# A change to a kernel

A Trainium2 kernel in Tile for eight cores. Each change is traced through the code before it is run; then its result is given, and at the end why.

## The inputs

From the reference program:

~~~python
D_MODEL = 1024
BATCH = 1
SEQ = 4096
DEPTH = 1
MIX_WIDTH = D_MODEL
GLA_HEADS = 4
GLA_WIDTH = MIX_WIDTH // 2
GLA_DV = GLA_WIDTH // GLA_HEADS
GLA_DK = GLA_DV // 2
GLA_QK = GLA_HEADS * GLA_DK
GLA_GATE_RANK = 16
GLA_GATE_NORM = 16.0
GDN_HEADS = 4
GDN_WIDTH = MIX_WIDTH - GLA_WIDTH
GDN_DK = GDN_WIDTH // GDN_HEADS
GDN_DV = GDN_DK
CONV_WIDTH = 4
CHUNK = 64
LN_EPS = 1e-5
RMS_EPS = 1e-6
ALPHA = (2.0 * DEPTH) ** 0.25
BETA_INIT = (8.0 * DEPTH) ** -0.25
IN_SIZES = (
    GLA_QK,
    GLA_QK,
    GLA_WIDTH,
    GLA_GATE_RANK,
    GLA_WIDTH,
    3 * GDN_WIDTH,
    GDN_HEADS,
    GDN_HEADS,
    GDN_WIDTH,
)
IN_COLS = sum(IN_SIZES)
kernel_name = 'hymba_gla_gdn_deepnorm_adaln'
_first_inputs = setup_float32
_narrow_inputs = setup_float32
~~~

The reference program's inputs, by name, type and shape, before any split over the cores:

~~~text
x: bfloat16 [1, 4096, 1024]
c: bfloat16 [1, 1024]
w_ada: bfloat16 [1, 1024, 3072]
b_ada: bfloat16 [1, 3072]
w_in: bfloat16 [1, 1024, 3608]
gla_w_gate_up: bfloat16 [1, 16, 256]
gla_b_gate: bfloat16 [1, 256]
gla_norm_w: bfloat16 [1, 128]
gdn_conv_w: bfloat16 [1, 4, 1536]
gdn_a_log: bfloat16 [1, 4]
gdn_dt_bias: bfloat16 [1, 4]
gdn_norm_w: bfloat16 [1, 128]
w_out: bfloat16 [1, 1024, 1024]
ln_w: bfloat16 [1, 1024]
ln_b: bfloat16 [1, 1024]
~~~

## The kernel

This version passes the check below. Parts that the changes do not touch are left out, as marked.

~~~python
import numpy as np
import ml_dtypes
from concourse import bass, mybir
from concourse.libnrt import PhysicalAddress, get_dma_mask_from_physical, logical_to_physical_core_id
from concourse.kernels.custom_comms.mesh import tile_mesh_allgather_device, tile_mesh_alltoall_device
BF = mybir.dt.bfloat16
F32 = mybir.dt.float32
AF = mybir.ActivationFunctionType
OP = mybir.AluOpType
GROUPS = [list(range(8))]
ALPHA = 2.0 ** 0.25
MESH = ("core_a", "core_b", "hbm")
LEVELS = (2, 4, 8, 16, 32, 64)
def input_shard_spec():
    return {"w_ada": (None, None, MESH), "b_ada": (None, MESH)}
def _const_table():
    r = np.arange(128)
    p, f = r[:, None], r[None, :]
    eye = (p == f).astype(np.float32)
    cols = [
        ("I", eye),
        ("TRI", (p <= f).astype(np.float32)),
# ... lines 23 to 41 left out
def kernel(tc, ins, outs):
# ... lines 43 to 45 left out
    table_d = nc.inline_tensor(table, name="const_table")
    flags_np = np.ones((8, 128, 1), np.float32)
    flags_np[0] = 0.0
    flags_d = nc.inline_tensor(flags_np, name="halo_flags")
    pid_sp = nc.sync.partition_id()
    from contextlib import ExitStack
    es = ExitStack()
    with es:
        cpool = es.enter_context(tc.sbuf_pool(name="consts", bufs=1))
        wpool = es.enter_context(tc.sbuf_pool(name="weights", bufs=1))
        hp = es.enter_context(tc.sbuf_pool(name="half", bufs=1))
        dp = es.enter_context(tc.sbuf_pool(name="dbl", bufs=2))
        psA = es.enter_context(tc.psum_pool(name="psA", bufs=3))
        drp = es.enter_context(tc.tile_pool(name="drp", bufs=1, space=bass.MemoryType.DRAM))
        psB = es.enter_context(tc.psum_pool(name="psB", bufs=3))
        psC = es.enter_context(tc.psum_pool(name="psC", bufs=2))
        cnt = [0]
        def pa(shape=(128, 512), dt=F32):
            cnt[0] += 1
            return psA.tile(list(shape), dt, name=f"pa{cnt[0]}", tag="mm")
        def pb(shape=(128, 512), dt=F32):
            cnt[0] += 1
            return psB.tile(list(shape), dt, name=f"pb{cnt[0]}", tag="mx")
        def pc_(shape=(128, 512), dt=F32):
            cnt[0] += 1
            return psC.tile(list(shape), dt, name=f"pc{cnt[0]}", tag="mc")
        mm = nc.tensor.matmul
        act = nc.scalar.activation
        V = nc.vector
        G = nc.gpsimd
        I32 = mybir.dt.int32
        def bc(ap2, n):
            return ap2.unsqueeze(1).broadcast_to([128, n, ap2.shape[1]])
        def sb(x):
            return x.unsqueeze(2).broadcast_to([128, 4, 128])
        tiny = cpool.tile([128, 128], BF, name="tiny")
        V.memset(tiny[:], 0.0)
        ct = cpool.tile([128, table.shape[1]], BF, name="ct")
        nc.sync.dma_start(out=tiny[0:8, :], in_=ins["c"][0, :].rearrange("(k p) -> k p", p=128))
        nc.sync.dma_start(out=tiny[8:11, :], in_=ins["b_ada"][0, :].rearrange("(t p) -> t p", p=128))
        nc.scalar.dma_start(out=ct[:, 0:128], in_=table_d[:, 0:128])
        nc.scalar.dma_start(out=tiny[12:60, :], in_=ins["gdn_conv_w"][0].rearrange("j (c p) -> j c p", p=128))
        wada = hp.tile([128, 8, 384], BF, name="wada", tag="scr")
        nc.sync.dma_start(out=wada[:], in_=ins["w_ada"][0].rearrange("(k p) n -> p k n", p=128))
        nc.scalar.dma_start(out=tiny[60:61, :], in_=ins["gla_norm_w"][0:1, :])
        nc.scalar.dma_start(out=tiny[61:62, :], in_=ins["gdn_norm_w"][0:1, :])
        def C(n):
            o, w = offs[n]
            return ct[:, o : o + w]
        I = C("I")
        halo = hp.tile([128, 1024], BF, name="halo", tag="attT0")
        G.memset(halo[:], 0.0)
        xs = []
        def load_x(h):
            xt = cpool.tile([128, 2, 1024], BF, name=f"xt{h}")
            xs.append(xt)
            base = pid_sp * 256 + h * 2048
            nc.sync.dma_start(
                out=xt[:], in_=ins["x"][0, bass.ds(base, 256), :].rearrange("(t p) n -> p t n", p=128)
            )
        load_x(0)
        nc.sync.dma_start(out=ct[:, 128:], in_=table_d[:, 128:])
        for h in range(2):
            hb = (pid_sp * 256 + (h * 2048 + 4093)) % 4096
            nc.sync.dma_start(out=halo[4 * h + 1 : 4 * h + 4, :], in_=ins["x"][0, bass.ds(hb, 3), :])
        win = ins["w_in"][0].rearrange("(k p) n -> p k n", p=128)
        wsm = wpool.tile([128, 8, 128], BF, name="wsm")
        G.memset(wsm[:], 0.0)
        nc.scalar.dma_start(out=wsm[:, :, 0:16], in_=win[:, :, 1024:1040])
        nc.scalar.dma_start(out=wsm[:, :, 32:40], in_=win[:, :, 3088:3096])
        gup = wpool.tile([128, 256], BF, name="gup")
        G.memset(gup[:], 0.0)
        nc.scalar.dma_start(out=gup[0:16, :], in_=ins["gla_w_gate_up"][0])
        nc.scalar.dma_start(out=gup[64:65, :], in_=ins["gla_b_gate"][0:1, :])
        def wload(name, a, n):
            t = wpool.tile([128, 8, n], BF, name=name, tag=name)
            nc.sync.dma_start(out=t[:], in_=win[:, :, a : a + n])
            return t
        flag = cpool.tile([128, 1], F32, name="flag")
        nc.sync.dma_start(out=flag[:], in_=flags_d[bass.ds(pid_sp, 1), :, :].rearrange("a p o -> p (a o)"))
        hd = cpool.tile([128, 8], BF, name="hd")
        nc.scalar.dma_start(out=hd[:, 0:4], in_=ins["gdn_a_log"][0, :].partition_broadcast(128))
        nc.scalar.dma_start(out=hd[:, 4:8], in_=ins["gdn_dt_bias"][0, :].partition_broadcast(128))
        w_k = wload("w_k", 2064, 512)
        w_q = wload("w_q", 1552, 512)
        w_vv = wload("w_vv", 2576, 512)
        w_qkv = [w_q, w_k, w_vv]
        w_gqk = wload("w_gqk", 0, 512)
        w_v = wload("w_v", 512, 512)
        load_x(1)
        w_og = wpool.tile([128, 2, 8, 512], BF, name="w_og", tag="w_og")
        nc.sync.dma_start(out=w_og[:, 0], in_=win[:, :, 1040:1552])
        nc.sync.dma_start(out=w_og[:, 1], in_=win[:, :, 3096:3608])
        wo = wpool.tile([128, 8, 1024], BF, name="wout")
        nc.sync.dma_start(out=wo[:], in_=ins["w_out"][0].rearrange("(k p) n -> p k n", p=128))
        ptn = pb((128, 128), BF)
        nc.tensor.transpose(out=ptn[:], in_=tiny[:], identity=I)
        tinyT = cpool.tile([128, 64], F32, name="tinyT")
        V.tensor_copy(out=tinyT[:], in_=ptn[:, 0:64])
        c_sb = cpool.tile([128, 8], BF, name="c_sb")
        V.tensor_copy(out=c_sb[:], in_=ptn[:, 0:8])
        convf = tinyT[:, 12:60].rearrange("p (j c) -> p j c", j=4)
        pm = pb()
        for t in range(3):
            for k in range(8):
                mm(pm[:, t : t + 1], lhsT=wada[:, k, t * 128 : (t + 1) * 128], rhs=c_sb[:, k : k + 1],
                   start=(k == 0), stop=(k == 7))
        mod_m = cpool.tile([128, 3], F32, name="mod_m")
        V.tensor_tensor(out=mod_m[:], in0=pm[:, 0:3], in1=tinyT[:, 8:11], op=OP.add)
        mod = cpool.tile([128, 8, 3], F32, name="mod")
        tile_mesh_allgather_device(tc, mod[:], mod_m[:], "R p f -> S p R f", replica_groups=GROUPS)
        dg = wpool.tile([128, 12, 4, 128], BF, name="dg", tag="dg")
        def diag(cs):
            for c in cs:
                for j in range(4):
                    V.tensor_scalar(out=dg[:, c, j, :], in0=I, scalar1=convf[:, j, c : c + 1], scalar2=None, op0=OP.mult)
        nwh = cpool.tile([128, 2], F32, name="nwh")
        V.tensor_scalar(out=nwh[:], in0=tinyT[:, 60:62], scalar1=0.5, scalar2=None, op0=OP.mult)
        n1 = {}
        for s in LEVELS[:-1]:
            n1[s] = wpool.tile([128, 8, 128], BF, name=f"n1_{s}")
            G.tensor_copy(out=n1[s][:], in_=bc(I, 8))
        n1[64] = wpool.tile([128, 8, 64], BF, name="n1_64")
        sbd = wpool.tile([128, 2, 2, 2, 128], BF, name="sbd")
        G.memset(sbd[:], 0.0)
        qbd = wpool.tile([128, 2, 2, 256], BF, name="qbd")
        G.memset(qbd[:], 0.0)
        nexpa = cpool.tile([128, 4], F32, name="nexpa")
        act(nexpa[:], hd[:, 0:4], AF.Exp)
        V.tensor_scalar(out=nexpa[:], in0=nexpa[:], scalar1=-1.0, scalar2=None, op0=OP.mult)
        modf = mod[:].rearrange("p r t -> p (r t)")
        sc1 = cpool.tile([128, 8], F32, name="sc1")
        V.tensor_scalar(out=sc1[:], in0=modf[:, 8:16], scalar1=1.0, scalar2=None, op0=OP.add)
        shf = modf[:, 0:8]
        def scale_wout():
            gcol = cpool.tile([128, 8], BF, name="gcol")
            V.tensor_scalar(out=gcol[:], in0=modf[:, 16:24], scalar1=1.0, scalar2=1.0 / ALPHA, op0=OP.add, op1=OP.mult)
            grep_ = hp.tile([128, 1024], BF, name="grep", tag="BK")
            for n in range(2):
                pg = pc_()
                for q in range(4):
                    mm(pg[:, q * 128 : (q + 1) * 128], lhsT=gcol[:, n * 4 + q : n * 4 + q + 1].broadcast_to([128, 128]),
                       rhs=I, start=True, stop=True)
                act(grep_[:, n * 512 : (n + 1) * 512], pg[:], AF.Copy)
                yield
            for k in range(8):
                V.tensor_tensor(out=wo[:, k, :], in0=wo[:, k, :], in1=grep_[:], op=OP.mult)
                yield
        rcnt = [0]
        def rsqrt(dst, x, shape):
            rcnt[0] += 1
            xi = dp.tile([128] + list(shape), F32, name=f"rqx{rcnt[0]}", tag="rqx")
            ya = dp.tile([128] + list(shape), F32, name=f"rqa{rcnt[0]}", tag="rqa")
            yb = dp.tile([128] + list(shape), F32, name=f"rqb{rcnt[0]}", tag="rqb")
            V.tensor_scalar(out=xi[:].bitcast(I32), in0=x.bitcast(I32), scalar1=1, scalar2=None, op0=OP.logical_shift_right)
            V.tensor_scalar(out=ya[:].bitcast(I32), in0=xi[:].bitcast(I32), scalar1=-1, scalar2=0x5F3759DF,
                            op0=OP.mult, op1=OP.add)
            for i in range(3):
                V.tensor_tensor(out=yb[:], in0=ya[:], in1=ya[:], op=OP.mult)
                V.scalar_tensor_tensor(out=yb[:], in0=yb[:], scalar=-0.5, in1=x, op0=OP.mult, op1=OP.mult)
                V.scalar_tensor_tensor(out=(dst if i == 2 else ya[:]), in0=yb[:], scalar=1.5, in1=ya[:],
                                       op0=OP.add, op1=OP.mult)
        st = [dict(), dict()]
        hTs = [hp.tile([128, 8, 260], BF, name=f"hT{h}") for h in range(2)]
        qkvT = hp.tile([128, 12, 256], BF, name="qkvT")
        glaqk = hp.tile([128, 2, 2, 256], BF, name="glaqk")
        def h_transpose(h):
            xt, hT = xs[h], hTs[h]
            for t in range(2):
                px = pa((128, 8, 128), BF)
                for k in range(8):
                    nc.tensor.transpose(out=px[:, k, :], in_=xt[:, t, k * 128 : (k + 1) * 128], identity=I)
                for k in range(8):
                    o = hT[:, k, 4 + t * 128 : 4 + (t + 1) * 128]
                    if k % 2 == 0:
                        V.tensor_scalar(out=o, in0=px[:, k, :], scalar1=sc1[:, k : k + 1], scalar2=shf[:, k : k + 1],
                                        op0=OP.mult, op1=OP.add)
                    else:
                        act(o, px[:, k, :], AF.Identity, bias=shf[:, k : k + 1], scale=sc1[:, k : k + 1])
                yield
            if h == 0:
                ph = pa((128, 8, 8), BF)
                for k in range(8):
                    nc.tensor.transpose(out=ph[:, k, :], in_=halo[:, k * 128 : (k + 1) * 128], identity=I[:, 0:8])
                hh = cpool.tile([128, 8, 8], F32, name="hh")
                V.tensor_tensor(out=hh[:], in0=ph[:], in1=sc1[:].unsqueeze(2).broadcast_to([128, 8, 8]), op=OP.mult)
                V.tensor_tensor(out=hh[:], in0=hh[:], in1=shf.unsqueeze(2).broadcast_to([128, 8, 8]), op=OP.add)
                V.tensor_scalar(out=hT[:, :, 0:4], in0=hh[:, :, 0:4], scalar1=flag[:], scalar2=None, op0=OP.mult)
                V.tensor_copy(out=hTs[1][:, :, 0:4], in_=hh[:, :, 4:8])
                yield
        def qkv_part(h, order):
            hT = hTs[h]
            pend = []
            def conv(c, r0, r1):
                pc = pa((128, 2, 256))
                for e, r in ((0, r0), (1, r1)):
                    for j in range(4):
                        mm(pc[:, e, :], lhsT=dg[:, c + e, j, :], rhs=r[:, 1 + j : 257 + j],
                           start=(j == 0), stop=(j == 3))
                th = dp.tile([128, 2, 256], BF, name=f"th{h}_{c}", tag="th")
                act(th[:], pc[:], AF.Tanh, scale=0.5)
                V.scalar_tensor_tensor(out=qkvT[:, c : c + 2, :], in0=th[:], scalar=1.0, in1=pc[:],
                                       op0=OP.add, op1=OP.mult)
                if c < 8:
                    sq = hp.tile([128, 2, 256], BF, name=f"sq{h}_{c}", tag=f"sq{c}")
                    G.tensor_tensor(out=sq[:], in0=qkvT[:, c : c + 2, :], in1=qkvT[:, c : c + 2, :], op=OP.mult)
                    st[h][f"sq{c}"] = sq
            for c in order:
                raws = []
                for e in range(2):
                    pr = pa((128, 260))
                    w = w_qkv[c // 4]
                    cc = (c + e) % 4
                    for k in range(8):
                        mm(pr[:], lhsT=w[:, k, cc * 128 : (cc + 1) * 128], rhs=hT[:, k, 0:260], start=(k == 0), stop=(k == 7))
                    raw = dp.tile([128, 260], BF, name=f"raw{h}_{c + e}", tag=f"raw{e}")
                    act(raw[:], pr[:], AF.Copy)
                    raws.append(raw)
                    yield
                    if e == 0 and pend:
                        conv(*pend.pop())
                        yield
                pend.append((c, raws[0], raws[1]))
            conv(*pend.pop())
            yield
        def gqk(h):
            S, hT = st[h], hTs[h]
            for i, o in ((1, 256), (0, 0)):
                pt = pa((128, 2, 256))
                for g in range(2):
                    for k in range(8):
                        mm(pt[:, g, :], lhsT=w_gqk[:, k, o + g * 128 : o + (g + 1) * 128], rhs=hT[:, k, 4:260],
                           start=(k == 0), stop=(k == 7))
                    if g == 0:
                        yield
                act(glaqk[:, i], pt[:], AF.Copy)
                yield
        def vproj(h):
            S, hT = st[h], hTs[h]
            if h == 0:
                vt = hp.tile([128, 2, 512], BF, name="vt0")[:]
            else:
                dgl = wpool.tile([128, 12, 4, 128], BF, name="dgl", tag="dg")[:].rearrange("p a b c -> p (a b c)")
                S["dgl"] = dgl
                vt = dgl[:, 0:1024].rearrange("p (a b) -> p a b", a=2)
            S["vt"] = vt
            for t in range(2):
                pv = pa()
                for k in range(8):
                    mm(pv[:], lhsT=hT[:, k, 4 + t * 128 : 4 + (t + 1) * 128], rhs=w_v[:, k, :], start=(k == 0), stop=(k == 7))
                    if k == 3:
                        yield
                act(vt[:, t, :], pv[:], AF.Copy)
                yield
        def ogproj(h):
            S, hT = st[h], hTs[h]
            if h == 0:
                sil = hp.tile([128, 2, 2, 512], BF, name="sil0", tag="sil0")[:]
# ... lines 304 to 306 left out
            for t in range(2):
                for e in range(2):
# ... lines 309 to 314 left out
                    th = dp.tile([128, 512], BF, name=f"tg{h}_{e}_{t}", tag="th")
# ... lines 316 to 318 left out
        def small_gates(h):
# ... lines 320 to 323 left out
            smT = hp.tile([128, 256], BF, name=f"smT{h}", tag="smT")
# ... lines 325 to 332 left out
            scr = hp.tile([128, 6160], BF, name=f"scr{h}", tag="scr")
            pos = [0]
            def carve(shape, dt):
                n = int(np.prod(shape)) * (2 if dt == F32 else 1)
                ap = scr[:, pos[0] : pos[0] + n]
                pos[0] += n
                assert pos[0] <= 6160
                if dt == F32:
                    ap = ap.bitcast(F32)
                if len(shape) > 1:
                    names = "abcd"[: len(shape)]
                    ap = ap.rearrange("p (" + " ".join(names) + ") -> p " + " ".join(names),
                                      **{k: v for k, v in zip(names, shape)})
                return ap
# ... lines 347 to 353 left out
            GT = carve([2, 4, 128], BF)
            S["GT"] = GT
            S["az"] = scr[:, 0:512].rearrange("p (a b c) -> p a b c", a=2, b=2)
            xa = dp.tile([128, 2, 4], F32, name=f"xa{h}", tag="xa")
            V.tensor_tensor(out=xa[:], in0=pab[:, :, 0:4], in1=bc(hd[:, 4:8], 2), op=OP.add)
            tb = dp.tile([128, 2, 4], F32, name=f"tb{h}", tag="tb")
# ... lines 360 to 365 left out
            sp = dp.tile([128, 8], F32, name=f"sp{h}", tag="sp")
            V.scalar_tensor_tensor(out=sp[:], in0=xa[:].rearrange("p t h -> p (t h)"), scalar=0.0, in1=az[:, 512:520],
                                   op0=OP.max, op1=OP.add)
            gb = dp.tile([128, 2, 4], BF, name=f"gb{h}", tag="gb")
            V.tensor_tensor(out=gb[:], in0=sp[:].rearrange("p (t h) -> p t h", t=2), in1=bc(nexpa[:], 2), op=OP.mult)
            gf = gb[:].rearrange("p t h -> p (t h)")
            gf32 = dp.tile([128, 8], F32, name=f"gf32{h}", tag="gf32")
# ... lines 373 to 375 left out
            be = dp.tile([128, 2, 4], F32, name=f"be{h}", tag="be")
# ... lines 377 to 388 left out
            ed = dp.tile([128, 3, 2, 4], F32, name=f"ed{h}", tag="ed")
# ... lines 390 to 392 left out
            for t in range(2):
# ... lines 394 to 397 left out
                L = hp.tile([128, 4, 128], BF, name=f"L{h}{t}", tag=f"L{t}")
# ... lines 399 to 401 left out
            for t in range(2):
# ... lines 403 to 405 left out
                LT = hp.tile([128, 4, 128], BF, name=f"LT{h}{t}", tag=f"LT{t}")
# ... lines 407 to 410 left out
                Et = hp.tile([128, 4, 128], BF, name=f"E{h}{t}", tag=f"E{t}")
# ... lines 412 to 418 left out
            def fl(t):
                return t.rearrange("p g t -> p (g t)")
# ... lines 421 to 424 left out
            dec = hp.tile([128, 2, 2], F32, name=f"dec{h}", tag=f"dec{h}")
# ... lines 426 to 428 left out
        def gla_local(h):
            S = st[h]
            e1, e2, e3, e4 = S["e"]
            V.tensor_tensor(out=e2, in0=glaqk[:, 1], in1=e2, op=OP.mult)
            for g2 in range(2):
                sl = slice(64 * g2, 64 * g2 + 64)
                V.tensor_tensor(out=qbd[sl, :, g2, :], in0=glaqk[sl, 0], in1=e1[sl], op=OP.mult)
            G.tensor_tensor(out=e4, in0=glaqk[:, 1], in1=e4, op=OP.mult)
            if h == 0:
                attT = hp.tile([128, 1024], BF, name="attT0", tag="attT0")[:].rearrange("p (a b c) -> p a b c", a=2, b=4)
                qb = hp.tile([128, 2, 256], BF, name="qb0")[:]
                upd = hp.tile([128, 2, 2, 128], BF, name="upd0")[:]
            else:
                sl1 = S["slot1"]
                attT = sl1[:, 2048:3072].rearrange("p (a b c) -> p a b c", a=2, b=4)
                qb = sl1[:, 3072:3584].rearrange("p (a b) -> p a b", a=2)
                upd = sl1[:, 3584:4096].rearrange("p (a b c) -> p a b c", a=2, b=2)
            G.tensor_tensor(out=qb, in0=glaqk[:, 0], in1=e3, op=OP.mult)
            kp, kd, vt = e2, e4, S["vt"]
            S["attT"], S["qb"], S["upd"] = attT, qb, upd
            yield
            pts = []
            for t in range(2):
                ts = slice(t * 128, (t + 1) * 128)
                pt = pc_((128, 4, 128))
                for g in range(2):
                    mm(pt[:, 2 * g : 2 * g + 2, :], lhsT=kp[:, g, ts], rhs=qbd[:, g, :, ts], start=True, stop=True)
                V.tensor_tensor(out=attT[:, t], in0=pt[:], in1=bc(C("TRI"), 4), op=OP.mult)
            yield
            pkt = pc_((128, 2, 2, 128), BF)
            for t in range(2):
                for g in range(2):
                    nc.tensor.transpose(out=pkt[:, t, g, :], in_=kd[:, g, t * 128 : (t + 1) * 128], identity=I)
            kdT = S["az"]
            act(kdT, pkt[:], AF.Copy)
            yield
            for t in range(2):
                pu = pc_((128, 2, 256))
                for g in range(2):
                    mm(pu[:, g, :], lhsT=kdT[:, t, g, :], rhs=vt[:, t, g * 256 : (g + 1) * 256], start=True, stop=True)
                act(upd[0:64, t], pu[0:64, :, 0:128], AF.Copy)
                act(upd[64:128, t], pu[64:128, :, 128:256], AF.Copy)
            yield
            dec = S["dec"]
            EX = hp.tile([128, 8, 228], BF, name=f"EX{h}", tag="EX")
            S["EX"] = EX
            dd = dp.tile([128, 2], F32, name=f"dd{h}", tag="dd")
            V.tensor_tensor(out=dd[:], in0=dec[:, 0, :], in1=dec[:, 1, :], op=OP.mult)
            V.memset(EX[:, :, 225:228], 0.0)
            for g in range(2):
                V.scalar_tensor_tensor(out=EX[:, 4 * g : 4 * g + 4, 192:224],
                                       in0=upd[:, 0, g, :].rearrange("p (a b) -> p a b", a=4),
                                       scalar=dec[:, 1, g : g + 1],
                                       in1=upd[:, 1, g, :].rearrange("p (a b) -> p a b", a=4), op0=OP.mult, op1=OP.add)
                V.tensor_copy(out=EX[:, 4 * g : 4 * g + 4, 224:225],
                              in_=dd[:, g : g + 1].unsqueeze(1).broadcast_to([128, 4, 1]))
            yield
        GX = hp.tile([128, 2, 8, 128], BF, name="GX")
        Z = hp.tile([128, 8, 128], BF, name="Z")[:]
        mix0 = hp.tile([128, 8192], BF, name="mix0", tag="mix0")
        RHS = mix0[:, 0:2048].rearrange("p (a b c) -> p a b c", a=2, b=4)
        qE = hp.tile([128, 2, 4, 128], BF, name="qE")
        M0 = hp.tile([128, 4, 128], BF, name="M0")
        GA, X = GX[:, 0], GX[:, 1]
        def split(tl, s, par):
            return tl.rearrange("p q (b e s) -> p q b e s", e=2, s=s)[:, :, :, par, :]
        def slots(h):
            S = st[h]
            S["slot0"] = wpool.tile([128, 8, 512], BF, name="slot0", tag="w_q")[:].rearrange("p a b -> p (a b)")
            S["slot1"] = wpool.tile([128, 8, 512], BF, name="slot1", tag="w_k")[:].rearrange("p a b -> p (a b)")
        def gdn_local(h):
            S = st[h]
            ed, be = S["ed"], S["be"]
            if h == 0:
                KQ = mix0[:, 2048:4096].rearrange("p (a b c) -> p a b c", a=2, b=4)
                UW = mix0[:, 4096:6144].rearrange("p (a b c) -> p a b c", a=2, b=4)
                MTQ = mix0[:, 6144:8192].rearrange("p (z a b c) -> p z a b c", z=2, a=2, b=4)
            else:
                sl0, sl1 = S["slot0"], S["slot1"]
                KQ = sl0[:, 0:2048].rearrange("p (a b c) -> p a b c", a=2, b=4)
                UW = sl0[:, 2048:4096].rearrange("p (a b c) -> p a b c", a=2, b=4)
                MTQ = sl1[:, 0:2048].rearrange("p (z a b c) -> p z a b c", z=2, a=2, b=4)
            if h == 0:
                B0 = hp.tile([128, 4, 128], BF, name="B00")[:]
# ... lines 513 to 522 left out
            ssk = dp.tile([128, 2, 4], F32, name=f"ssk{h}", tag="ssk")
            V.tensor_scalar(out=ssk[:], in0=pss[:, :, 4:8], scalar1=4e-6, scalar2=None, op0=OP.add)
            rk2 = dp.tile([128, 2, 4], F32, name=f"rk2{h}", tag="rk2")
            V.reciprocal(out=rk2[:], in_=ssk[:])
            brk2 = dp.tile([128, 2, 4], F32, name=f"brk2{h}", tag="brk2")
            V.tensor_tensor(out=brk2[:], in0=be[:], in1=rk2[:], op=OP.mult)
            nb = dp.tile([128, 2, 4], F32, name=f"nb{h}", tag="nb")
            V.tensor_scalar(out=nb[:], in0=brk2[:], scalar1=-1.0, scalar2=None, op0=OP.mult)
            for t in range(2):
# ... lines 532 to 535 left out
                L = S["L"][t]
                for hh in range(4):
                    V.scalar_tensor_tensor(out=L[:, hh, :], in0=pA[:, hh, :], scalar=nb[:, t, hh : hh + 1], in1=L[:, hh, :],
                                           op0=OP.mult, op1=OP.mult)
                V.tensor_tensor(out=GA[:, 4 * t : 4 * t + 4, :], in0=L[:], in1=bc(I, 4), op=OP.add)
                V.tensor_tensor(out=X[:, 4 * t : 4 * t + 4, :], in0=GA[:, 4 * t : 4 * t + 4, :], in1=bc(C("X1M"), 4), op=OP.mult)
                yield
            c2 = dp.tile([128, 2, 4], F32, name=f"c2{h}", tag="c2")
            V.tensor_tensor(out=c2[:], in0=brk2[:], in1=ed[:, 0], op=OP.mult)
            for t in range(2):
                pz1 = pb((128, 4, 128), BF)
                for p in range(4):
                    nc.tensor.transpose(out=pz1[:, p, :], in_=GA[:, 4 * t + p, :], identity=I)
                V.tensor_tensor(out=Z[:, 4 * t : 4 * t + 4, :], in0=pz1[:], in1=bc(C("Z1M"), 4), op=OP.mult)
                yield
            def side():
                for t in range(2):
                    ts = slice(t * 128, (t + 1) * 128)
                    pk = pb((128, 4, 128), BF)
                    for c in range(4):
                        nc.tensor.transpose(out=pk[:, c, :], in_=qkvT[:, 4 + c, ts], identity=I)
# ... lines 557 to 560 left out
                for t in range(2):
                    ts = slice(t * 128, (t + 1) * 128)
                    pQ = pb((128, 4, 128))
                    for hh in range(4):
                        mm(pQ[:, hh, :], lhsT=qkvT[:, 4 + hh, ts], rhs=qkvT[:, hh, ts], start=True, stop=True)
                    V.tensor_tensor(out=KQ[:, t, :, 128:256], in0=pQ[:], in1=S["LT"][t][:], op=OP.mult)
                    G.tensor_tensor(out=qE[:, t], in0=qkvT[:, 0:4, ts], in1=S["E"][t][:], op=OP.mult)
                    yield
                pss = pb((128, 2, 4))
                for c in (0, 2):
                    for e in range(2):
                        for t in range(2):
                            mm(pss[:, t, c + e : c + e + 1], lhsT=S[f"sq{c}"][:, e, t * 128 : (t + 1) * 128],
                               rhs=C("ONES")[:, 0:1], start=True, stop=True)
                epsq = hp.tile([128, 2, 4], F32, name=f"epsq{h}")
                V.tensor_scalar(out=epsq[:], in0=pss[:], scalar1=4e-6, scalar2=1e-6 * 128, op0=OP.add, op1=OP.mult)
                S["epsq"] = epsq
                rk = dp.tile([128, 2, 4], F32, name=f"rk{h}", tag="rk")
                rsqrt(rk[:], ssk[:], (2, 4))
                c1 = dp.tile([128, 2, 4], F32, name=f"c1{h}", tag="c1")
                V.scalar_tensor_tensor(out=c1[:], in0=be[:], scalar=0.5, in1=rk[:], op0=OP.mult, op1=OP.mult)
                yield
                for t in range(2):
                    ts = slice(t * 128, (t + 1) * 128)
                    pv = pb((128, 4, 128), BF)
                    for c in range(4):
                        nc.tensor.transpose(out=pv[:, c, :], in_=qkvT[:, 8 + c, ts], identity=I)
                    V.tensor_tensor(out=RHS[:, t, :, 0:128], in0=pv[:], in1=sb(c1[:, t, :]), op=OP.mult)
                    yield
            sd = side()
            for s in LEVELS:
                nb_ = 64 // s
                last = s == LEVELS[-1]
                lm = C(f"LM{s}").rearrange("p (b s) -> p b s", s=s).unsqueeze(1).broadcast_to([128, 4, nb_, s])
                def odd(q0, q1):
                    return n1[s][:, q0:q1, :].unsqueeze(2) if last else split(n1[s][:], s, 1)[:, q0:q1]
                for t in range(2):
                    p1 = pb((128, 4, 64))
                    for p in range(4):
                        mm(p1[:, p, :], lhsT=GA[:, 4 * t + p, :], rhs=split(Z, s, 1)[:, 4 * t + p], start=True, stop=True)
                    V.tensor_tensor(out=odd(4 * t, 4 * t + 4), in0=p1[:].rearrange("p q (b s) -> p q b s", s=s), in1=lm, op=OP.mult)
                yield
                next(sd, None)
                for t in range(2):
                    p3 = pb((128, 4, 64))
                    for p in range(4):
                        q = 4 * t + p
                        mm(p3[:, p, :], lhsT=X[:, q, :], rhs=odd(q, q + 1)[:, 0], start=True, stop=True)
                    act(split(Z, s, 1)[:, 4 * t : 4 * t + 4], p3[:].rearrange("p q (b s) -> p q b s", s=s), AF.Copy)
                    if not last:
                        p2 = pb((128, 4, 64))
                        for p in range(4):
                            q = 4 * t + p
                            mm(p2[:, p, :], lhsT=n1[s][:, q, :], rhs=split(X, s, 0)[:, q], start=True, stop=True)
                        act(split(X, s, 0)[:, 4 * t : 4 * t + 4], p2[:].rearrange("p q (b s) -> p q b s", s=s), AF.Copy)
                yield
                next(sd, None)
            for _ in sd:
                pass
# ... lines 620 to 651 left out
            EX = S["EX"]
# ... lines 653 to 664 left out
        def exchange(h):
            S = st[h]
            EV = hp.tile([128, 8, 228], BF, name=f"EV{h}", tag="EV")
            S["EV"] = EV
            tile_mesh_alltoall_device(tc, EV[:], S["EX"][:], "R p S f -> S p R f", replica_groups=GROUPS)
        ST = [hp.tile([128, 9, 96], BF, name=f"ST{h}") for h in range(2)]
        V.memset(ST[0][:, 0, :], 0.0)
        def chain(h):
            S = st[h]
            EV, T = S["EV"], ST[h]
            if h == 1:
                V.tensor_copy(out=T[:, 0, :], in_=ST[0][:, 8, :])
            dcol = hp.tile([128, 8], F32, name=f"dc{h}", tag="dcol")
            V.tensor_copy(out=dcol[:], in_=EV[:, :, 224])
            for c in range(8):
                if c == 7:
                    back(h)
                    if h == 1:
                        break
                pS = pb((128, 64))
                mm(pS[:], lhsT=EV[:, c, 0:128], rhs=T[:, c, 0:64], start=True, stop=True)
                V.tensor_tensor(out=T[:, c + 1, 0:64], in0=pS[:], in1=EV[:, c, 128:192], op=OP.add)
                V.scalar_tensor_tensor(out=T[:, c + 1, 64:96], in0=T[:, c, 64:96], scalar=dcol[:, c : c + 1],
                                       in1=EV[:, c, 192:224], op0=OP.mult, op1=OP.add)
                yield
        def back(h):
            S = st[h]
            BK = hp.tile([128, 8, 96], BF, name=f"BK{h}", tag="BK")
            S["BK"] = BK
            tile_mesh_alltoall_device(tc, BK[:], ST[h][:, 0:8, :], "R p S f -> S p R f", replica_groups=GROUPS)
        def states(h):
            S = st[h]
            BK = S["BK"]
            S["S0"] = [BK[:, 2 * hh : 2 * hh + 2, 0:64] for hh in range(4)]
            S1 = hp.tile([128, 2, 256], BF, name=f"S1{h}", tag="sq4")[:].rearrange("p a b -> p (a b)").rearrange("p (a b) -> p a b", a=4)
            S["S1"] = [S1[:, hh, :] for hh in range(4)]
            p1 = pb((128, 4, 128))
            for hh in range(4):
                mm(p1[:, hh, :], lhsT=S["MT"][:, 0, hh, :], rhs=S["S0"][hh], start=True, stop=True)
            V.tensor_tensor(out=S1, in0=p1[:], in1=S["B0"], op=OP.add)
            for g2 in range(2):
                sl = slice(64 * g2, 64 * g2 + 64)
                bk = BK[sl, :, 64:96].rearrange("p (g i) f -> p g i f", g=2)
                G.tensor_copy(out=sbd[sl, 0, :, g2, :].rearrange("p g (i f) -> p g i f", i=4), in_=bk)
                for g in range(2):
                    V.scalar_tensor_tensor(out=sbd[sl, 1, g, g2, :].rearrange("p (i f) -> p i f", i=4), in0=bk[:, g],
                                           scalar=S["dec"][sl, 0, g : g + 1],
                                           in1=S["upd"][sl, 0, g, :].rearrange("p (i f) -> p i f", i=4),
                                           op0=OP.mult, op1=OP.add)
        def outputs(h):
            S = st[h]
            states(h)
            yield
            oscs = [wpool.tile([128, 8, 512], BF, name=f"osc{h}{t}", tag=("w_vv", "w_gqk")[t])[:].rearrange("p a b -> p (a b)")
                    for t in range(2)]
            for t in range(2):
                osc = oscs[t]
                px = pb if h == 1 and t == 0 else pc_
                pd = px((128, 4, 128))
                for hh in range(4):
                    mm(pd[:, hh, :], lhsT=S["KQ"][:, t, hh, 128:256], rhs=S["UW"][:, t, hh, 0:128], start=True, stop=False)
                    mm(pd[:, hh, :], lhsT=S["QpT"][:, t, hh, :], rhs=S[f"S{t}"][hh], start=False, stop=True)
                pg = px((128, 4, 128))
                for g in range(2):
                    mm(pg[:, 2 * g : 2 * g + 2, :], lhsT=S["qb"][:, g, t * 128 : (t + 1) * 128], rhs=sbd[:, t, g, :, :],
# ... lines 730 to 734 left out
                ss = dp.tile([128, 8], F32, name=f"ss{h}{t}", tag="ss")
                junk = dp.tile([128, 128], BF, name=f"jk{h}{t}", tag="junk")
                for hh in range(4):
                    act(junk[:], pd[:, hh, :], AF.Square, accum_out=ss[:, 4 + hh : 5 + hh])
                for hh in range(4):
                    act(junk[:], pg[:, hh, :], AF.Square, accum_out=ss[:, hh : hh + 1])
                yield
                rs = dp.tile([128, 8], F32, name=f"rs{h}{t}", tag="rs")
                V.tensor_scalar(out=rs[:, 0:4], in0=ss[:, 0:4], scalar1=1.0 / 128, scalar2=64e-6, op0=OP.mult, op1=OP.add)
                V.scalar_tensor_tensor(out=rs[:, 4:8], in0=ss[:, 4:8], scalar=1.0 / 128, in1=S["epsq"][:, t, :],
                                       op0=OP.mult, op1=OP.add)
                rsqrt(rs[:], rs[:], (8,))
                yield
                y = osc[:, 0:1024].rearrange("p (a b) -> p a b", a=8)
                for i in range(8):
                    src = pg if i < 4 else pd
                    V.scalar_tensor_tensor(out=y[:, i, :], in0=src[:, i % 4, :], scalar=rs[:, i : i + 1],
                                           in1=S["sil"][:, t, i // 4, (i % 4) * 128 : (i % 4 + 1) * 128],
                                           op0=OP.mult, op1=OP.mult)
                yield
                yield
                py = pa((128, 8, 128), BF)
                for i in range(8):
                    nc.tensor.transpose(out=py[:, i, :], in_=y[:, i, :], identity=I)
                yT = osc[:, 1024:2048].rearrange("p (a b) -> p a b", a=8)
                for i in range(2):
                    act(yT[:, 4 * i : 4 * i + 4, :], py[:, 4 * i : 4 * i + 4, :], AF.Copy, scale=nwh[:, i : i + 1])
                yield
                st6 = dp.tile([128, 2, 6], F32, name=f"st6{h}{t}", tag="st6")
                pzs = []
                for n in range(2):
                    pz = pa()
                    pzs.append(pz)
                    mm(pz[:], lhsT=I, rhs=xs[h][:, t, n * 512 : (n + 1) * 512], start=True, stop=False)
                    for k in range(8):
                        mm(pz[:], lhsT=yT[:, k, :], rhs=wo[:, k, n * 512 : (n + 1) * 512], start=False, stop=(k == 7))
                        if k == 3:
                            yield
                    V.bn_stats(out=st6[:, n, :], in_=pz[:])
                    yield
                mv = dp.tile([128, 2], F32, name=f"mv{h}{t}", tag="mv")
                V.bn_aggr(out=mv[:], in_=st6[:].rearrange("p a b -> p (a b)"))
                rstd = dp.tile([128, 1], F32, name=f"rstd{h}{t}", tag="rstd")
                V.tensor_scalar(out=mv[:, 1:2], in0=mv[:, 1:2], scalar1=1e-5 / (ALPHA * ALPHA), scalar2=None, op0=OP.add)
                rsqrt(rstd[:], mv[:, 1:2], (1,))
                nmu = dp.tile([128, 1], F32, name=f"nmu{h}{t}", tag="nmu")
                V.scalar_tensor_tensor(out=nmu[:], in0=mv[:, 0:1], scalar=-1.0, in1=rstd[:], op0=OP.mult, op1=OP.mult)
                zn = osc[:, 2048:3072]
                ob = osc[:, 3072:4096]
                for n in range(2):
                    ns = slice(n * 512, (n + 1) * 512)
                    act(zn[:, ns], pzs[n][:], AF.Identity, bias=nmu[:], scale=rstd[:])
                if h == 0:
                    G.tensor_tensor(out=ob, in0=zn, in1=late["w"], op=OP.mult)
                else:
                    V.tensor_tensor(out=ob, in0=zn, in1=late["w"], op=OP.mult)
                V.tensor_tensor(out=ob, in0=ob, in1=late["b"], op=OP.add)
                yield
                send_out(h, t, ob)
                yield
        POOL, SP = mybir.EngineType.Pool, mybir.EngineType.SP
        def send_out(h, t, ob):
            rows = out[0, h * 2048 : (h + 1) * 2048, :].rearrange("(s t p) n -> t s p n", s=8, t=2, p=128)[t]
            if h == 0:
                recv = drp.tile([8, 128, 1024], BF, name=f"evo{h}{t}")
                slot = lambda r: recv[r]
            else:
                if t == 0:
                    recv = wpool.tile([128, 2, 8, 512], BF, name="recv0", tag="w_og")
                    flat = recv[:].rearrange("p a b c -> p (a b c)")
                else:
                    recv = hp.tile([128, 8192], BF, name="recv1", tag="mix0")
                    flat = recv[:]
                slot = lambda r: flat[:, r * 1024 : (r + 1) * 1024]
            nc.sync.dma_start(out=rows[0], in_=ob)
            with tc.collective(replica_groups=GROUPS, shared_outs=[recv[:]], sems=1, stream=f"out{h}{t}") as cc:
                (sem,) = cc.sems
                for arm in tc.SwitchCoreId([POOL, SP], n=128):
                    rank = arm.logical % 8
                    phys = [logical_to_physical_core_id(arm.logical - rank + r) for r in range(8)]
                    if rank == 0:
                        cc.wait_entry_barrier(synchronizes=[recv[:]])
                        inc = sum(bin(get_dma_mask_from_physical(phys[r], phys[0])).count("1") for r in range(1, 8))
                        cc.wait_inc(sem, inc, acquire=[recv[:]])
                        if h == 0:
                            for r in range(1, 8):
                                nc.sync.dma_start(out=rows[r], in_=slot(r))
                        else:
                            nc.sync.dma_start(out=rows[1:8].rearrange("s p n -> p s n"),
                                              in_=flat[:, 1024:8192].rearrange("p (s n) -> p s n", s=7))
                    else:
                        pa_ = PhysicalAddress.from_phys(phys[0])
                        cc.remote_dma(slot(rank), ob, remote_sem=sem, pid=pa_.pnc, routing_id=pa_.rid,
                                      dma_engine_mask=get_dma_mask_from_physical(phys[rank], phys[0]))
        late = {}
        def late_loads():
            tl = wpool.tile([128, 8, 512], BF, name="late", tag="w_v")
            late["ln"] = tl
            late["w"] = tl[:, 4:6, :].rearrange("p a b -> p (a b)")
            late["b"] = tl[:, 6:8, :].rearrange("p a b -> p (a b)")
            nc.sync.dma_start(out=late["w"], in_=ins["ln_w"][0, :].partition_broadcast(128))
            nc.sync.dma_start(out=late["b"], in_=ins["ln_b"][0, :].partition_broadcast(128))
            yield
        def run(level, gen):
            with tc.high_priority(offset=tc.cur_priority - level * 4000):
                for _ in gen:
                    pass
        def once(fn, *args):
            fn(*args)
            yield
        run(1, h_transpose(0))
        run(1, once(diag, (4, 5, 6, 7)))
        run(2, small_gates(0))
        run(2, qkv_part(0, (4, 6)))
        run(3, once(diag, (0, 1, 2, 3)))
        run(4, once(diag, (8, 9, 10, 11)))
        run(4, qkv_part(0, (0, 2, 8, 10)))
        run(5, gqk(0))
        run(5, vproj(0))
        run(5, gla_local(0))
        run(3, gdn_local(0))
        run(3, once(exchange, 0))
        run(10, scale_wout())
        run(6, h_transpose(1))
        run(6, small_gates(1))
        run(6, qkv_part(1, (4, 6)))
        run(7, qkv_part(1, (0, 2, 8, 10)))
        run(3, chain(0))
        run(8, gqk(1))
        run(8, vproj(1))
        slots(1)
        run(8, gla_local(1))
        run(3, gdn_local(1))
        run(3, once(exchange, 1))
        run(10, late_loads())
        run(10, ogproj(0))
        run(10, outputs(0))
        run(12, ogproj(1))
        run(3, chain(1))
        run(9, outputs(1))
~~~

## The check

Each version is built for the chip and then run in the instruction-level simulator with its race detector on. The run must end, and the outputs must be finite and agree with the reference within bounds. A version can fail by a data race, a semaphore race, a deadlock, NaN or inf, wrong values, a read of memory that it has not written, or a refusal by the build. The simulator fills memory that was never written with NaN and refuses most reads of bytes that still belong to an earlier tile. Tile gives a tile its slot at its first write; tiles of one tag take their slots in the order in which the code first writes them, while other ready work may be reordered; a deadlock over slots is found when the kernel is built.

## Change 1, to the kernel above

~~~diff
--- before.py
+++ after.py
@@ -82,13 +82,13 @@
         V.memset(tiny[:], 0.0)
         ct = cpool.tile([128, table.shape[1]], BF, name="ct")
         nc.sync.dma_start(out=tiny[0:8, :], in_=ins["c"][0, :].rearrange("(k p) -> k p", p=128))
-        nc.sync.dma_start(out=tiny[8:11, :], in_=ins["b_ada"][0, :].rearrange("(t p) -> t p", p=128))
         nc.scalar.dma_start(out=ct[:, 0:128], in_=table_d[:, 0:128])
+        nc.scalar.dma_start(out=tiny[8:11, :], in_=ins["b_ada"][0, :].rearrange("(t p) -> t p", p=128))
         nc.scalar.dma_start(out=tiny[12:60, :], in_=ins["gdn_conv_w"][0].rearrange("j (c p) -> j c p", p=128))
         wada = hp.tile([128, 8, 384], BF, name="wada", tag="scr")
-        nc.sync.dma_start(out=wada[:], in_=ins["w_ada"][0].rearrange("(k p) n -> p k n", p=128))
-        nc.scalar.dma_start(out=tiny[60:61, :], in_=ins["gla_norm_w"][0:1, :])
-        nc.scalar.dma_start(out=tiny[61:62, :], in_=ins["gdn_norm_w"][0:1, :])
+        nc.sync.dma_start(out=wada[:, 0:4], in_=ins["w_ada"][0, 0:512].rearrange("(k p) n -> p k n", p=128))
+        nc.sync.dma_start(out=wada[:, 4:8], in_=ins["w_ada"][0, 512:1024].rearrange("(k p) n -> p k n", p=128))
+        nw = cpool.tile([128, 2], BF, name="nw")
         def C(n):
             o, w = offs[n]
             return ct[:, o : o + w]
@@ -104,7 +104,6 @@
                 out=xt[:], in_=ins["x"][0, bass.ds(base, 256), :].rearrange("(t p) n -> p t n", p=128)
             )
         load_x(0)
-        nc.sync.dma_start(out=ct[:, 128:], in_=table_d[:, 128:])
         for h in range(2):
             hb = (pid_sp * 256 + (h * 2048 + 4093)) % 4096
             nc.sync.dma_start(out=halo[4 * h + 1 : 4 * h + 4, :], in_=ins["x"][0, bass.ds(hb, 3), :])
@@ -121,18 +120,21 @@
             t = wpool.tile([128, 8, n], BF, name=name, tag=name)
             nc.sync.dma_start(out=t[:], in_=win[:, :, a : a + n])
             return t
+        w_k = wload("w_k", 2064, 512)
+        nc.sync.dma_start(out=ct[:, 128:], in_=table_d[:, 128:])
         flag = cpool.tile([128, 1], F32, name="flag")
         nc.sync.dma_start(out=flag[:], in_=flags_d[bass.ds(pid_sp, 1), :, :].rearrange("a p o -> p (a o)"))
         hd = cpool.tile([128, 8], BF, name="hd")
         nc.scalar.dma_start(out=hd[:, 0:4], in_=ins["gdn_a_log"][0, :].partition_broadcast(128))
         nc.scalar.dma_start(out=hd[:, 4:8], in_=ins["gdn_dt_bias"][0, :].partition_broadcast(128))
-        w_k = wload("w_k", 2064, 512)
         w_q = wload("w_q", 1552, 512)
         w_vv = wload("w_vv", 2576, 512)
         w_qkv = [w_q, w_k, w_vv]
         w_gqk = wload("w_gqk", 0, 512)
         w_v = wload("w_v", 512, 512)
         load_x(1)
+        nc.scalar.dma_start(out=nw[:, 0:1], in_=ins["gla_norm_w"][0, :].unsqueeze(1))
+        nc.scalar.dma_start(out=nw[:, 1:2], in_=ins["gdn_norm_w"][0, :].unsqueeze(1))
         w_og = wpool.tile([128, 2, 8, 512], BF, name="w_og", tag="w_og")
         nc.sync.dma_start(out=w_og[:, 0], in_=win[:, :, 1040:1552])
         nc.sync.dma_start(out=w_og[:, 1], in_=win[:, :, 3096:3608])
@@ -160,7 +162,7 @@
                 for j in range(4):
                     V.tensor_scalar(out=dg[:, c, j, :], in0=I, scalar1=convf[:, j, c : c + 1], scalar2=None, op0=OP.mult)
         nwh = cpool.tile([128, 2], F32, name="nwh")
-        V.tensor_scalar(out=nwh[:], in0=tinyT[:, 60:62], scalar1=0.5, scalar2=None, op0=OP.mult)
+        V.tensor_scalar(out=nwh[:], in0=nw[:], scalar1=0.5, scalar2=None, op0=OP.mult)
         n1 = {}
         for s in LEVELS[:-1]:
             n1[s] = wpool.tile([128, 8, 128], BF, name=f"n1_{s}")
@@ -200,11 +202,13 @@
             V.tensor_scalar(out=xi[:].bitcast(I32), in0=x.bitcast(I32), scalar1=1, scalar2=None, op0=OP.logical_shift_right)
             V.tensor_scalar(out=ya[:].bitcast(I32), in0=xi[:].bitcast(I32), scalar1=-1, scalar2=0x5F3759DF,
                             op0=OP.mult, op1=OP.add)
-            for i in range(3):
-                V.tensor_tensor(out=yb[:], in0=ya[:], in1=ya[:], op=OP.mult)
-                V.scalar_tensor_tensor(out=yb[:], in0=yb[:], scalar=-0.5, in1=x, op0=OP.mult, op1=OP.mult)
-                V.scalar_tensor_tensor(out=(dst if i == 2 else ya[:]), in0=yb[:], scalar=1.5, in1=ya[:],
-                                       op0=OP.add, op1=OP.mult)
+            for sub, o in ((3.0, ya[:]), (12.0, dst)):
+                if shape == (1,):
+                    V.scalar_tensor_tensor(out=yb[:], in0=ya[:], scalar=x, in1=ya[:], op0=OP.mult, op1=OP.mult)
+                else:
+                    V.tensor_tensor(out=yb[:], in0=ya[:], in1=ya[:], op=OP.mult)
+                    V.tensor_tensor(out=yb[:], in0=yb[:], in1=x, op=OP.mult)
+                V.scalar_tensor_tensor(out=o, in0=yb[:], scalar=sub, in1=ya[:], op0=OP.subtract, op1=OP.mult)
         st = [dict(), dict()]
         hTs = [hp.tile([128, 8, 260], BF, name=f"hT{h}") for h in range(2)]
         qkvT = hp.tile([128, 12, 256], BF, name="qkvT")
@@ -230,7 +234,8 @@
                 hh = cpool.tile([128, 8, 8], F32, name="hh")
                 V.tensor_tensor(out=hh[:], in0=ph[:], in1=sc1[:].unsqueeze(2).broadcast_to([128, 8, 8]), op=OP.mult)
                 V.tensor_tensor(out=hh[:], in0=hh[:], in1=shf.unsqueeze(2).broadcast_to([128, 8, 8]), op=OP.add)
-                V.tensor_scalar(out=hT[:, :, 0:4], in0=hh[:, :, 0:4], scalar1=flag[:], scalar2=None, op0=OP.mult)
+                st[0]["h_last"] = V.tensor_scalar(out=hT[:, :, 0:4], in0=hh[:, :, 0:4], scalar1=flag[:], scalar2=None,
+                                                  op0=OP.mult)
                 V.tensor_copy(out=hTs[1][:, :, 0:4], in_=hh[:, :, 4:8])
                 yield
         def qkv_part(h, order):
@@ -573,12 +578,12 @@
                             mm(pss[:, t, c + e : c + e + 1], lhsT=S[f"sq{c}"][:, e, t * 128 : (t + 1) * 128],
                                rhs=C("ONES")[:, 0:1], start=True, stop=True)
                 epsq = hp.tile([128, 2, 4], F32, name=f"epsq{h}")
-                V.tensor_scalar(out=epsq[:], in0=pss[:], scalar1=4e-6, scalar2=1e-6 * 128, op0=OP.add, op1=OP.mult)
+                V.tensor_scalar(out=epsq[:], in0=pss[:], scalar1=4e-6, scalar2=1e-6 * 128 * 256, op0=OP.add, op1=OP.mult)
                 S["epsq"] = epsq
                 rk = dp.tile([128, 2, 4], F32, name=f"rk{h}", tag="rk")
                 rsqrt(rk[:], ssk[:], (2, 4))
                 c1 = dp.tile([128, 2, 4], F32, name=f"c1{h}", tag="c1")
-                V.scalar_tensor_tensor(out=c1[:], in0=be[:], scalar=0.5, in1=rk[:], op0=OP.mult, op1=OP.mult)
+                V.scalar_tensor_tensor(out=c1[:], in0=be[:], scalar=0.5 / 16, in1=rk[:], op0=OP.mult, op1=OP.mult)
                 yield
                 for t in range(2):
                     ts = slice(t * 128, (t + 1) * 128)
@@ -719,7 +724,7 @@
                     for t in range(2)]
             for t in range(2):
                 osc = oscs[t]
-                px = pb if h == 1 and t == 0 else pc_
+                px, py_, pz_ = ((pc_, pa, pa), (pc_, pa, pa), (pb, pa, pa), (pc_, pb, pb))[2 * h + t]
                 pd = px((128, 4, 128))
                 for hh in range(4):
                     mm(pd[:, hh, :], lhsT=S["KQ"][:, t, hh, 128:256], rhs=S["UW"][:, t, hh, 0:128], start=True, stop=False)
@@ -740,8 +745,8 @@
                     act(junk[:], pg[:, hh, :], AF.Square, accum_out=ss[:, hh : hh + 1])
                 yield
                 rs = dp.tile([128, 8], F32, name=f"rs{h}{t}", tag="rs")
-                V.tensor_scalar(out=rs[:, 0:4], in0=ss[:, 0:4], scalar1=1.0 / 128, scalar2=64e-6, op0=OP.mult, op1=OP.add)
-                V.scalar_tensor_tensor(out=rs[:, 4:8], in0=ss[:, 4:8], scalar=1.0 / 128, in1=S["epsq"][:, t, :],
+                V.tensor_scalar(out=rs[:, 0:4], in0=ss[:, 0:4], scalar1=2.0, scalar2=64e-6 * 256, op0=OP.mult, op1=OP.add)
+                V.scalar_tensor_tensor(out=rs[:, 4:8], in0=ss[:, 4:8], scalar=2.0, in1=S["epsq"][:, t, :],
                                        op0=OP.mult, op1=OP.add)
                 rsqrt(rs[:], rs[:], (8,))
                 yield
@@ -753,7 +758,7 @@
                                            op0=OP.mult, op1=OP.mult)
                 yield
                 yield
-                py = pa((128, 8, 128), BF)
+                py = py_((128, 8, 128), BF)
                 for i in range(8):
                     nc.tensor.transpose(out=py[:, i, :], in_=y[:, i, :], identity=I)
                 yT = osc[:, 1024:2048].rearrange("p (a b) -> p a b", a=8)
@@ -763,7 +768,7 @@
                 st6 = dp.tile([128, 2, 6], F32, name=f"st6{h}{t}", tag="st6")
                 pzs = []
                 for n in range(2):
-                    pz = pa()
+                    pz = pz_()
                     pzs.append(pz)
                     mm(pz[:], lhsT=I, rhs=xs[h][:, t, n * 512 : (n + 1) * 512], start=True, stop=False)
                     for k in range(8):
@@ -775,7 +780,8 @@
                 mv = dp.tile([128, 2], F32, name=f"mv{h}{t}", tag="mv")
                 V.bn_aggr(out=mv[:], in_=st6[:].rearrange("p a b -> p (a b)"))
                 rstd = dp.tile([128, 1], F32, name=f"rstd{h}{t}", tag="rstd")
-                V.tensor_scalar(out=mv[:, 1:2], in0=mv[:, 1:2], scalar1=1e-5 / (ALPHA * ALPHA), scalar2=None, op0=OP.add)
+                V.tensor_scalar(out=mv[:, 1:2], in0=mv[:, 1:2], scalar1=256.0, scalar2=256.0 * 1e-5 / (ALPHA * ALPHA),
+                                op0=OP.mult, op1=OP.add)
                 rsqrt(rstd[:], mv[:, 1:2], (1,))
                 nmu = dp.tile([128, 1], F32, name=f"nmu{h}{t}", tag="nmu")
                 V.scalar_tensor_tensor(out=nmu[:], in0=mv[:, 0:1], scalar=-1.0, in1=rstd[:], op0=OP.mult, op1=OP.mult)
@@ -784,10 +790,7 @@
                 for n in range(2):
                     ns = slice(n * 512, (n + 1) * 512)
                     act(zn[:, ns], pzs[n][:], AF.Identity, bias=nmu[:], scale=rstd[:])
-                if h == 0:
-                    G.tensor_tensor(out=ob, in0=zn, in1=late["w"], op=OP.mult)
-                else:
-                    V.tensor_tensor(out=ob, in0=zn, in1=late["w"], op=OP.mult)
+                V.tensor_tensor(out=ob, in0=zn, in1=late["w"], op=OP.mult)
                 V.tensor_tensor(out=ob, in0=ob, in1=late["b"], op=OP.add)
                 yield
                 send_out(h, t, ob)
@@ -842,26 +845,27 @@
         def once(fn, *args):
             fn(*args)
             yield
+        run(1, once(diag, (4, 5, 6, 7)))
         run(1, h_transpose(0))
-        run(1, once(diag, (4, 5, 6, 7)))
         run(2, small_gates(0))
         run(2, qkv_part(0, (4, 6)))
-        run(3, once(diag, (0, 1, 2, 3)))
-        run(4, once(diag, (8, 9, 10, 11)))
+        with tc.issue_after(st[0]["h_last"].ins):
+            run(3, once(diag, (0, 1, 2, 3)))
+            run(4, once(diag, (8, 9, 10, 11)))
         run(4, qkv_part(0, (0, 2, 8, 10)))
+        run(6, h_transpose(1))
         run(5, gqk(0))
         run(5, vproj(0))
         run(5, gla_local(0))
         run(3, gdn_local(0))
         run(3, once(exchange, 0))
-        run(10, scale_wout())
-        run(6, h_transpose(1))
         run(6, small_gates(1))
         run(6, qkv_part(1, (4, 6)))
         run(7, qkv_part(1, (0, 2, 8, 10)))
         run(3, chain(0))
         run(8, gqk(1))
         run(8, vproj(1))
+        run(9, scale_wout())
         slots(1)
         run(8, gla_local(1))
         run(3, gdn_local(1))
~~~

### Trace

1. The diff, in order.
   - Setup loads: `tiny[8:11]` moves to the scalar queue. `wada` is loaded in two halves. Rows 60 and 61 of `tiny` are no longer loaded. New `nw` [128,2] BF.
   - `ct[:, 128:]` moves after `w_k`; `w_k` moves ahead of `flag` and `hd`; two column loads fill `nw`.
   - `nwh` reads `nw` instead of `tinyT[:, 60:62]`.
   - `rsqrt`: two steps with constants 3.0 and 12.0, plus a pointer-scalar form for shape `(1,)`.
   - `h_transpose` stores a handle, `h_last`.
   - `epsq`, `c1`, `rs` and `mv` get new constants.
   - `outputs`: `py` and `pz` take their pools from a table by `2*h+t` (tags mm, mx, mc). `ob` always uses Vector.
   - Schedule: `diag` precedes `h_transpose(0)`; two diags sit under `issue_after`; `h_transpose(1)` moves before `gqk(0)`; `scale_wout()` moves from before `chain(0)` to after `vproj(1)`, at level 9.

2. Setup loads. Do the halves of `wada` cover all of it? Rows 0:512 give k=0..3 and rows 512:1024 give k=4..7, so all eight k are written before `pm` reads them. Rows 60 and 61 of `tiny` are zero from `V.memset(tiny[:], 0.0)`, so the transpose of `tiny` meets no unwritten bytes. `convf` takes columns 12:60 and `mod_m` takes 8:11, both still loaded.

3. `nw`. Columns 0 and 1 are each written on 128 partitions, from a 128-element norm vector as the old one-row load shows. Both loads stand in the code before `V.tensor_scalar(out=nwh[:], in0=nw[:], ...)`. The tile tracks that dependency, and bf16 in to F32 out is legal on VectorE.

4. `ct[:, 128:]`. Could a reader of those columns now stand ahead of the load? Between the old and new places only `x`, `halo`, `wsm`, `gup` and `w_k` are touched, and `I` is columns 0:128. No reader is passed.

5. `rsqrt` algebra. One Newton step is y1 = -0.5·y(xy²-3). The first new step gives a = y(xy²-3) = -2·y1. The second gives a(xa²-12) = -2·y1·4(x·y1²-3) = 16·y2. The result is positive and 16 times the root's reciprocal.
   - `c1`: 0.5/16 cancels the 16.
   - `rs[:, 0:4]`: 256/128 = 2.0 and 64e-6·256 make the argument 256 times larger, so the result is 16/16.
   - `rs[:, 4:8]`: 2.0 with `epsq` times 256 agrees.
   - `mv`: var·256 + 256·eps agrees.

   With `rsqrt(rs[:], rs[:], (8,))` the output overwrites `x`, but the last operation reads only `yb` and `ya`. In the `(1,)` form `x` is `mv[:, 1:2]`, a [128,1] F32 scalar, which is legal. An initial guess off by about 3.4% leaves near 5e-6 after two steps, below bf16 resolution.

6. `issue_after`. Could `h_last` wait on the diags held behind it? `h_last` needs `hh` and `flag`; `hh` needs `ph`, `sc1` and `shf`; `ph` needs `halo`, `I` and an "mm" slot. None of these reads `dg[:, 0:4]` or `dg[:, 8:12]`. The edges point one way only, and `run(1, h_transpose(0))` has set the handle before it is used.

7. `h_transpose(1)`. It uses `xs[1]`, `hTs[1]` and two "mm" tiles, read by VectorE and ScalarE with `sc1` and `shf`. The `xs[1]` load has its own name. Those tiles drain without anything from `gqk(0)`.

8. The `py`/`pz` table. For h=1,t=1, `py` and both `pz` come from `pb` (3 buffers). `py` ends when `yT` is copied, and each `pz` ends at `zn`. For the other three, "mm" is used as before. No new mutual hold shows here.

9. `scale_wout()`. Which tags does it take? `grep_ = hp.tile([128, 1024], BF, name="grep", tag="BK")` and `pg = pc_()`, twice. `hp` has `bufs=1`, so "BK" is one slot; `psC` has `bufs=2`, so "mc" is two slots.

10. Order on "BK". `back(h)` creates `BK = hp.tile([128, 8, 96], ..., tag="BK")` and writes it by `tile_mesh_alltoall_device`. It is called at c=7 inside `chain(0)`. The old code order was grep, BK0, BK1. The new one is `run(3, chain(0))`, then `run(9, scale_wout())`, so BK0, grep, BK1. Grep's first write must wait for BK0's release.

11. When is BK0 released? Its readers are in `states(0)`: `S["S0"]` feeds the `p1` matmuls, and `bk` feeds the `sbd` copies. `outputs(0)` at t=0 then reads it in `mm(pd[:, hh, :], lhsT=S["QpT"][:, t, hh, :], rhs=S[f"S{t}"][hh], ...)` with `S0`. So the release follows the `pd` matmuls of `outputs(0)`, t=0. At t=1 `S1` is used, in another tile.

12. Order on "mc" from `scale_wout` on. First writes in code order: pg(n=0), pg(n=1), then `gla_local(1)`: two `pt`, `pkt`, two `pu`; then in `outputs(0)`, t=0, `px = pc_`, so `pd` and `pg`. Omitted lines may add others, which does not alter this order.

13. Could the two `pg` tiles leave their slots without "BK"? For n=0 the matmuls need only `gcol` and `I`, so pg0 takes a slot. Its only reader is `act(grep_[:, 0:512], pg[:], AF.Copy)`, grep's first write. For n=1, pg1 takes the second slot, and its reader writes `grep_[:, 512:1024]`. Both are held until grep has the "BK" slot.

14. Closing the chain. Grep waits for BK0's release; the release waits for the `pd` matmuls of `outputs(0)`; `pd` waits for an "mc" slot behind `gla_local(1)`'s tiles; those wait for pg0 or pg1; these wait for grep. Could reordering let `pd` go ahead of the pgs? Tiles of one tag are first written in code order, so no. Level 9 only changes priority among ready work. In the old order grep took an empty "BK" slot, so its copies drained at once.

15. Is the chain perhaps broken by `wo`? `outputs(0)` reads `wo` only at `pz`, later than `pd`, so it adds a wait and removes none. `gla_local(1)` is stuck too, and with it `exchange(1)` and `chain(1)`.

16. Weighing. Numbers, loads and the VectorE ordering hold as traced. The cycle between "BK" (one slot) and "mc" (two slots) does not depend on the schedule, since both sequences are fixed by code order. It is found when slots are given out, before any value is computed. The forecast is a deadlock over slots at build time.

Verdict before the run: it deadlocks (chance of passing: 4 in 100).

### Result

The version deadlocked.

~~~text
concourse.bass_interp.DeadlockException: Deadlock detected!
Tile recv0_3056 (needed by I-3059, InstRemoteDMABroadcastHostgenTriggerAnt from kernel.py::813) is waiting for a slot of tag 'w_og' of pool 'weights' (bufs=1); all of that tag's slots are held by w_og_164.
Tile recv1_3323 (needed by I-3326, InstRemoteDMABroadcastHostgenTriggerAnt from kernel.py::813) is waiting for a slot of tag 'mix0' of pool 'half' (bufs=1); all of that tag's slots are held by mix0_239.
Tile grep_1594 (needed by I-1600, InstActivation from kernel.py::191) is waiting for a slot of tag 'BK' of pool 'half' (bufs=1); all of that tag's slots are held by BK0_1524.
Tile pc145_1622 (needed by I-1623, InstMatmult from kernel.py::460) is waiting for a slot of tag 'mc' of pool 'psC' (bufs=2); all of that tag's slots are held by pc143_1595, pc144_1601.
If the tiles on a line above must be live at the same time, raise bufs= for their tag or give some of them another tag.
Core 0, ins I-1607, InstTensorTensor from kernel.py::194 deadlocked waiting for instruction I-1600, InstActivation from kernel.py::191 to complete in instruction I-1607
Core 0, ins I-1607, InstTensorTensor from kernel.py::194 deadlocked waiting for instruction I-1606, InstActivation from kernel.py::191 to complete in instruction I-1607
Core 0, ins I-1611, InstTensorTensor from kernels/ti
~~~

## Trying a fix

Steps 10 to 14 found it: `grep_1594` waits on "BK" for `BK0_1524`, and `pc145_1622` waits on "mc" for `pc143_1595` and `pc144_1601`. Grep must precede BK0; placing `scale_wout()` just before `chain(0)` does so, still at level 9, without spending SBUF on another tag.

~~~diff
--- before.py
+++ after.py
@@ -863,8 +863,8 @@
         run(6, qkv_part(1, (4, 6)))
         run(7, qkv_part(1, (0, 2, 8, 10)))
+        run(9, scale_wout())
         run(3, chain(0))
         run(8, gqk(1))
         run(8, vproj(1))
-        run(9, scale_wout())
         slots(1)
         run(8, gla_local(1))
~~~

Grep takes the empty "BK" slot, both `pg` tiles drain into it, and eight multiplies on `wo` release it before `back(0)` writes BK0. None of these needs `chain(0)`. The "mc" tiles ahead come from work independent of BK0, though `small_gates` is partly left out. No space is added. The remaining risk is a value or race fault in the rest of the change that the deadlock hid; the traced algebra makes that small. Chance of passing: 91 in 100.

The patched version passed the check.

The run confirms that the deadlock is gone and that the rest of change 1 passes the check; it was not run on a chip. The patch cures the ring. It gives up the place after `vproj(1)`: BK0 now waits for the eight multiplies on `wo`. "Grep must precede BK0" holds only while grep keeps "BK"; another tag on the `grep_` line is another place to mend, untested. The forecast's words on "mc" partly guess at left-out lines.

## Why change 1 failed

The rule that decides is the check's own: tiles of one tag are first written in the order in which the code writes them. Level 9 cannot change that order. In the original kernel `run(10, scale_wout())` stood before `run(3, chain(0))`, which let the copies out of `pg` drain before `back(0)` asked for "BK".

The build stops while the instructions are being ordered, so no program exists and nothing reaches a chip.

The trace in hindsight. The forecast was right, and by the real cause: steps 9 to 14 follow the ring, and step 14 decided it.

Step 1 is loose in one detail: "`py` and `pz` take their pools from a table by `2*h+t` (tags mm, mx, mc)". The table as a whole has those three tags, but `py_` and `pz_` are only `pa` or `pb`, so only mm and mx; `pc_` appears only as `px`. The step reached no conclusion from it.

Step 12 left open whether omitted lines add "mc" tiles. The message settles the part that matters: the two tiles of `scale_wout` hold both slots, and the next one is written by a matmul.

The failing run did not test the values of step 5; the patched version keeps those lines and passed the check.

To carry over. When a call is moved past another that uses the same tag, list each tag's first writes in the new code order, and follow what the holder's last reader waits for, including slots of other tags that the moved code itself holds.
